# A change to a kernel

A Trainium2 kernel in raw Bass. Each change is traced through the code before it is run; then its result is given, and at the end why.

## The inputs

From the reference program:

~~~python
D_MODEL = 1024
BATCH = 1
SEQ = 256
DEPTH = 2
DEC_BATCH = 8
DEC_SEQ = 1
PAST_LEN = 2048
PAGE_SIZE = 128
D_MIX = D_MODEL
W_A = D_MIX // 2
RG_BLOCKS = 8
RG_BW = W_A // RG_BLOCKS
CONV_W = 4
RG_C = 8.0
W_B = D_MIX - W_A
HG_HEADS = 4
HG_DK = W_B // HG_HEADS
HG_DV = W_B // HG_HEADS
HK = HG_HEADS * HG_DK
HG_CHUNK = 64
D_IN = 2 * W_A + 2 * HK + 2 * W_B
D_FF = ((8 * D_MODEL // 3 + 255) // 256) * 256
N_EXPERTS = 8
TOP_K = 2
N_DENSE = (DEPTH + 1) // 2
N_MOE = DEPTH // 2
EPS = 1e-6
kernel_name = "hymba_style_rglru_hgrn2_moe_adaln_decode"
F32 = jnp.float32
_drawn_inputs = setup_inputs
def setup_inputs(seed: int = 0) -> dict:
    key = jax.random.key(seed)
    ks = iter(jax.random.split(key, 40))
    def nrm(shape, scale=1.0):
        return jax.random.normal(next(ks), shape, F32) * scale
    u = jax.random.uniform(next(ks), (DEPTH, W_A), F32, minval=0.9, maxval=0.999)
    s = u ** (1.0 / RG_C)
    rg_lambda = jnp.log(s) - jnp.log1p(-s)
    return {
        "x_prompt": nrm((BATCH, SEQ, D_MODEL)),
        "x_sample": nrm((DEC_BATCH, DEC_SEQ, D_MODEL)),
        "c_prompt": nrm((BATCH, D_MODEL)),
        "c_sample": nrm((DEC_BATCH, D_MODEL)),
        "state_rglru_h": nrm((DEPTH, DEC_BATCH, W_A)),
        "state_rglru_conv": nrm((DEPTH, DEC_BATCH, CONV_W - 1, W_A)),
        "state_hgrn": nrm((DEPTH, DEC_BATCH, HG_HEADS, HG_DK, HG_DV), 0.5),
        "mod_w": nrm((DEPTH, D_MODEL, 6 * D_MODEL), 0.5 * D_MODEL ** -0.5),
        "mod_b": nrm((DEPTH, 6 * D_MODEL), 0.02),
        "norm1_g": 1.0 + nrm((DEPTH, D_MODEL), 0.02),
        "norm2_g": 1.0 + nrm((DEPTH, D_MODEL), 0.02),
        "w_in": nrm((DEPTH, D_MODEL, D_IN), D_MODEL ** -0.5),
        "conv_w": nrm((DEPTH, CONV_W, W_A), CONV_W ** -0.5),
        "conv_b": nrm((DEPTH, W_A), 0.02),
        "rg_wa": nrm((DEPTH, RG_BLOCKS, RG_BW, RG_BW), RG_BW ** -0.5),
        "rg_ba": nrm((DEPTH, W_A), 0.02),
        "rg_wx": nrm((DEPTH, RG_BLOCKS, RG_BW, RG_BW), RG_BW ** -0.5),
        "rg_bx": nrm((DEPTH, W_A), 0.02),
        "rg_lambda": rg_lambda,
        "rg_out_g": 1.0 + nrm((DEPTH, W_A), 0.02),
        "hg_lb_logits": nrm((DEPTH, HK), 0.1),
        "hg_norm_g": 1.0 + nrm((DEPTH, W_B), 0.02),
        "w_out": nrm((DEPTH, D_MIX, D_MODEL), D_MIX ** -0.5),
        "ffn_w1": nrm((N_DENSE, D_MODEL, D_FF), D_MODEL ** -0.5),
        "ffn_w3": nrm((N_DENSE, D_MODEL, D_FF), D_MODEL ** -0.5),
        "ffn_w2": nrm((N_DENSE, D_FF, D_MODEL), D_FF ** -0.5),
        "router_w": nrm((N_MOE, D_MODEL, N_EXPERTS), D_MODEL ** -0.5),
        "moe_w1": nrm((N_MOE, N_EXPERTS, D_MODEL, D_FF), D_MODEL ** -0.5),
        "moe_w3": nrm((N_MOE, N_EXPERTS, D_MODEL, D_FF), D_MODEL ** -0.5),
        "moe_w2": nrm((N_MOE, N_EXPERTS, D_FF, D_MODEL), D_FF ** -0.5),
        "final_g": 1.0 + nrm((D_MODEL,), 0.02),
    }
def setup_inputs(seed=0):
    import zlib
    import numpy as np
    out = dict(_drawn_inputs(seed))
    spreads = {}
    factors = {'norm1_g': 2.754,
     'norm2_g': 4.389,
     'rg_ba': 8.0,
     'rg_bx': 6.847,
     'rg_out_g': 23.43,
     'hg_norm_g': 8.0,
     'final_g': 7.749}
    for name, (base, spread) in spreads.items():
        noise = np.random.default_rng([zlib.crc32(name.encode()), seed]).standard_normal(out[name].shape)
        drawn = base * np.exp(spread * noise) if base else spread * noise
        out[name] = __import__('jax').numpy.asarray(drawn.astype(out[name].dtype))
    for name, factor in factors.items():
        out[name] = (out[name] * factor).astype(out[name].dtype)
    return out
~~~

## The kernel

This version passes the check below. Parts that the changes do not touch are left out, as marked.

~~~python
import concourse.bass as bass
from concourse import mybir
from contextlib import ExitStack
D = 1024
T = 256
NS = 8
N = T + NS
P = 128
KC = D // P
L = 2
WA = 512
AC = WA // P
H = 4
U = 3072 // P
F = 2816
FC = F // P
NE = 8
CW = 4
EPS = 1e-6
COND = 1 + NS
STRIP = 32
LOT = 128
MAXLOTS = NE + 2 * N // (LOT + 1)
G = F // 256
R = 9
SLAB = 2048
LEVELS = 8
def trunk(nc, a, o):
    fp32 = mybir.dt.float32
    i32 = mybir.dt.int32
    u32 = mybir.dt.uint32
    ALU = mybir.AluOpType
    ACT = mybir.ActivationFunctionType
    AX = mybir.AxisListType
    ctx = ExitStack()
    with ctx:
        def sb(name, shape, dt=fp32):
            return ctx.enter_context(nc.sbuf_tensor(name, shape, dt))
# ... lines 39 to 44 stand in the diff
        hT = sb("hT", [P, KC, N])
        par_at = nc.sbuf_base
        par = sb("par", [P, 5 * P])
        modT = sb("modT", [P, L, 6 * KC, COND])
        u_at = nc.sbuf_base
        uT = sb("uT", [P, U * N])
        mixed = nc.sbuf_base
        AT = sb("AT", [P, 2, H, P])
        ATx = sb("ATx", [P, H, P])
        vtok = sb("vtok", [P, 2, H, P])
        S = sb("S", [P, NS * H, P])
        oT = sb("oT", [P, H, N])
        bT = sb("bT", [P, H, T])
        y_at = nc.sbuf_base
        assert 4 * 3 * SLAB <= y_at - mixed - 4 * H * (N + T)
        yT = sb("yT", [P, KC, N])
        kept = nc.sbuf_base
        xaP = sb("xaP", [P, AC, CW - 1 + T])
        gw = sb("gw", [P, 2, AC, P])
        mixed_end = nc.sbuf_base
        short = nc.sbuf_base
        ar = sb("ar", [P, 7 * H * N])
        mask = sb("mask", [P, LEVELS, P], mybir.dt.uint8)
        ident = sb("ident", [P, P])
        ones = sb("ones", [P, P])
        mean = {w: sb(f"mean{w}", [P, P]) for w in (D, WA, P)}
        before = sb("before", [P, P])
        rtr = sb("rtr", [P, KC, NE])
        rs = sb("rs", [P, N])
        modA = sb("modA", [P, KC, COND])
        cond_flat = sb("cond", [P, KC * COND + STRIP - COND])
        strips = sb("strips", [P, COND])
        picks = sb("picks", [P, 4 * COND])
        lb = sb("lb", [P, L, H])
        omlb = sb("omlb", [P, L, H])
        coef = sb("coef", [P, L, AC])
        sm = sb("sm", [P, 16, 16])
        iota = sb("iota", [P, P])
        outc = sb("outc", [P, 80])
        eps = sb("eps", [P, 1])
        ridx = sb("ridx", [P, 3, NE], u32)
        gsl = sb("gsl", [P, 3, 2])
        wts = sb("wts", [P, 3, 2])
        tab = sb("tab", [P, 8], i32)
        gain2 = sb("second_gain", [P, KC, COND])
        rtrA = sb("router_by_gain", [P, KC, NE])
        xsA = sb("samples_by_gain", [P, KC, NS])
        lgc = sb("logit_parts", [P, 28])
        beyond = sb("beyond_last_token", [P, 1])
        f32r = mybir.dt.float32r
        def split_at(name, n, offset, words):
            return [[nc.alloc_sbuf_tensor_at(f"{name}_{part}{i}", [P, words], f32r,
                                             offset=offset + 4 * words * (2 * i + x))
                     for i in range(n)] for x, part in enumerate(("hi", "lo"))]
# ... lines 99 to 104 stand in the diff
        rt_flat = nc.alloc_sbuf_tensor_at("routing", [P, 24 * 3 * NE], fp32, offset=mixed + 6 * 4 * SLAB)
        assert 6 * 4 * SLAB + 4 * 24 * 3 * NE <= mixed_end - mixed
        (aH,), (aL,) = split_at("act", 1, short, 512)
        yrows = nc.alloc_sbuf_tensor_at("y_rows", [P, D], fp32, offset=short + 4 * 1024)
        yH = nc.alloc_sbuf_tensor_at("y_hi", [P, D], f32r, offset=short + 4 * 1024)
        yL = nc.alloc_sbuf_tensor_at("y_lo", [P, D], f32r, offset=short + 4 * 4608)
        ygated = nc.alloc_sbuf_tensor_at("y_gated", [P, D], fp32, offset=short + 4 * 5632)
        placed = nc.alloc_sbuf_tensor_at("placed", [P, 3 * P], f32r, offset=short + 4 * 3840)
        slot_hit = nc.alloc_sbuf_tensor_at("slot_hit", [P, 2, 3, P], fp32, offset=short + 4 * 3072)
        lot_hit = nc.alloc_sbuf_tensor_at("lot_hit", [P, 3, 2, 2 * MAXLOTS], fp32, offset=short + 4 * 3840)
        passed = nc.alloc_sbuf_tensor_at("lots_passed", [P, 3, 2, MAXLOTS + 1], fp32, offset=short + 4 * 4000)
        own_lot = nc.alloc_sbuf_tensor_at("own_lot", [P, 3, 2, MAXLOTS], fp32, offset=short + 4 * 4096)
        zero_rows = nc.alloc_sbuf_tensor_at("zero_rows", [P, 512], fp32, offset=mixed + 4 * (4 * SLAB + KC * N))
        xr = nc.alloc_sbuf_tensor_at("x_rows", [P, 2, D], fp32, offset=u_at + 4 * 3072)
        x8 = nc.alloc_sbuf_tensor_at("x_sample_rows", [P, D], fp32, offset=h_at)
        gate_p = nc.alloc_sbuf_tensor_at("gate_row_spread", [P, D], fp32, offset=h_at + 4 * D)
        fg_row = nc.alloc_sbuf_tensor_at("final_gain_row", [P, D], fp32, offset=x_at + 4 * D)
        squared = [nc.alloc_sbuf_tensor_at(f"squared_rows{j}", [P, D], fp32, offset=u_at + 4 * D * j) for j in range(2)]
        gate_slot = nc.alloc_sbuf_tensor_at("gate_rows_slots", [P, D], fp32, offset=u_at + 8 * D)
        tb = nc.alloc_sbuf_tensor_at("lot_tables", [P, 96], fp32, offset=u_at + 4 * 6208)
        tbi = nc.alloc_sbuf_tensor_at("lot_indices", [P, 32], u32, offset=u_at + 4 * 6304)
        assert 4 * (4 * SLAB + KC * N) <= kept - mixed
        fhH, fhL, faH, faL = (nc.alloc_sbuf_tensor_at(name, [P, n, N], f32r, offset=at_) for name, n, at_ in (
            ("h_hi", KC, mixed + 16 * SLAB), ("h_lo", KC, h_at), ("ffn_act_hi", FC, u_at),
            ("ffn_act_lo", FC, short)))
        ps = [ctx.enter_context(nc.psum_tensor(f"ps{i}", [P, 512], fp32)) for i in range(8)]
# ... lines 131 to 134 left out
        modrow = hT[:, :, :].rearrange("p c n -> p (c n)")[:, 0:512].rearrange("p (i n) -> p i n", i=2)
# ... lines 136 to 176 left out
        IT = 4 * R
# ... lines 178 to 187 left out
        row_home = {"hT": modrow,
# ... lines 189 to 192 left out
        full = [sem(f"slot_full{i}") for i in range(R)]
        used = sem("slab_used")
# ... lines 195 to 211 left out
        s_hs = sem("h_samples_ready")
        s_h = sem("h_ready")
# ... lines 214 to 238 left out
        s_vp = sem("v_transposed")
        s_v = sem("vtok_ready")
        s_kx = sem("ke_exp")
        s_ke = sem("ke_ready")
        s_kp = sem("ke_transposed")
        s_keT = sem("keT_ready")
        s_sf = sem("final_state_psum")
        s_sfs = sem("final_state_ready")
        s_op = sem("o_psum")
        s_o = sem("o_evacuated")
        s_vb = sem("v_broadcast")
        s_vbd = sem("v_broadcast_used")
        s_vk = sem("v_times_k")
        s_qf = sem("sample_q_times_f")
        s_sr = sem("sample_rows_psum")
        s_sre = sem("sample_rows_copied")
        s_osp = sem("o_sample_psum")
        s_osd = sem("o_sample_ready")
        s_os = sem("o_squared")
        s_oms = sem("o_mean_square")
        s_ors = sem("o_rsqrt")
        s_y = sem("y_ready")
        s_wp = sem("w_out_psum")
        s_x1 = sem("residual_chunk")
        s_x = sem("x_updated")
# ... lines 264 to 269 stand in the diff
        s_fs = sem("ffn_silu")
        s_fa = sem("ffn_act")
        s_faH = sem("ffn_act_hi")
        s_faL = sem("ffn_act_lo")
        s_fx = sem("ffn_down_used")
        s_fd = sem("last_ffn_first_block")
        s_lg = sem("logits_psum")
        s_htp = sem("h2_transposed")
        s_htk = sem("h2_rows_ready")
        s_ra = sem("router_by_gain_ready")
        s_xsA = sem("samples_by_gain_ready")
        s_lgk = sem("logit_shift_psum")
        s_lgs = sem("logit_shift")
        s_h2z = sem("h2_sample_rows_cleared")
        s_red = sem("router_exp_in")
        s_re = sem("router_exp")
        s_msk = sem("choice_mask")
        s_rk = sem("ranks_psum")
        s_tab = sem("lot_table")
        s_sel = sem("lot_choice")
        s_pkT = sem("picked_rows_turned_psum")
        s_pkd = sem("picked_rows_landed")
        s_hst = sem("h2_rows_stored")
        s_tbl = sem("table_steps")
        s_xtp = sem("table_and_rows_psum")
# ... lines 295 to 341 left out
        def slots(eng, i):
            def at(t):
                s = t % R
                per = len(range(s, LS, R))
                eng.wait_ge(full[s], i * (16 * per) + 16 * (LOADS[s] + t // R + 1))
                return ring[:, s, :]
# ... lines 348 to 350 left out
        def _(sp):
            loads = iter(LOAD_ORDER)
            def load(src, key):
                assert next(loads) == key
                s, n, prev = SLOT[key]
                if prev is not None:
                    sp.wait_ge(used, USED[prev])
                w = src.shape[1] * src.shape[2]
                dst = ring[:, s, 0:w].rearrange("p (k n) -> p k n", k=src.shape[1])
                sp.dma_start(dst, src).then_inc(full[s], 16)
# ... lines 361 to 368 left out
            for j in range(EARLY_SLABS):
                load(a["w_in"][0, ORDER_SLABS[j]], ("w_in", 0, j))
# ... lines 371 to 383 left out
            for l in range(L):
                fours(BEFORE_IN[l])
                for j, g in enumerate(ORDER_SLABS):
                    if l or j >= EARLY_SLABS:
                        load(a["w_in"][l, g], ("w_in", l, j))
# ... lines 389 to 398 left out
            def lot_slabs(e, i, first_lot):
                last = [None] * R
                for t in range(LS):
                    last[t % R] = t
                cur = list(last)
                new = [False] * R
                for t, (kind, b, h) in enumerate(LOT_ORDER):
                    s = t % R
                    if new[s]:
                        sp.wait_ge(s_lo, i * LS + cur[s] + 1)
                    elif first_lot:
                        sp.wait_ge(used, USED[HELD[s]])
# ... lines 411 to 414 left out
                    dst = ring[:, s, :]
                    sp.dma_start(dst, src).then_inc(full[s], 16)
# ... lines 417 to 430 left out
        def _(pool):
# ... lines 432 to 458 left out
            pool.wait_ge(used, FFN)
# ... lines 460 to 500 left out
            for j in range(2):
                for t, rows in enumerate((xr[:, 0, :], xr[:, 1, :], x8[0:NS, :])):
# ... lines 503 to 515 left out
        def _(pe):
            uses = iter(USE_ORDER)
            mm = nc.tensor.matmul
            def slab():
                s, n, _ = SLOT[next(uses)]
                pe.wait_ge(full[s], 16 * n)
                return ring[:, s, :]
            def warm(count):
                for _ in range(count):
# ... lines 525 to 540 left out
            def project():
# ... lines 542 to 549 left out
                last.then_inc(used, 1)
                mods[0] += 1
            def early(pair, blocks):
                for j in blocks:
                    s, n, _ = SLOT["w_in", 0, j // 2]
                    pe.wait_ge(full[s], 16 * n)
                    w = ring[:, s, 0:SLAB].rearrange("p (k n) -> p k n", k=KC)
                    for k in (2 * pair, 2 * pair + 1):
                        pe.wait_ge(s_h, k + 1)
                        last = mm(ps[EARLY_BANKS[j]][:, 0:N], w[:, k, j % 2 * P:(j % 2 + 1) * P], hT[:, k, :],
                                  start=(k == 0), stop=(k == KC - 1))
                    if k == KC - 1:
                        last.then_inc(s_up if j % 2 == 0 else used, 1)
            begun_four = []
            def project_four(g, chunks=range(KC)):
                if chunks[0] == 0:
                    begun_four[:] = [slab()[:, 0:2048].rearrange("p (k n) -> p k n", k=KC) for _ in range(4)]
# ... lines 567 to 572 left out
                if k == KC - 1:
                    last.then_inc(used, 4)
# ... lines 575 to 619 left out
            for _ in range(EARLY_SLABS):
# ... lines 621 to 649 left out
            def shift_logits():
                pe.wait_ge(s_rtr, 16)
                pe.wait_ge(s_vk, NS * L)
                for k in range(KC):
                    last = mm(ps[LOGITS[2]][0:NE, SHIFT_AT:SHIFT_AT + COND], rtr[:, k, :], modT[:, 1, 3 * KC + k, :],
                              start=(k == 0), stop=(k == KC - 1))
                last.then_inc(s_lgk, 1)
            def chunk_logits(c):
                if c == 0:
                    pe.wait_ge(s_ra, 1)
                pe.wait_ge(s_x1, KC + c + 1)
                for t in range(2):
                    mm(ps[LOGITS[t]][:, 0:NE], xT[:, c, t * P:(t + 1) * P], rtrA[:, c, :],
                       start=(c == 0), stop=(c == KC - 1))
            def layer(l):
                for g in BEFORE_IN[l]:
                    project_four(g, range(FOUR_SPLIT, KC))
                begun = len(EARLY_BANKS) if l == 0 else 0
                for j in range(begun, U):
                    if j % 2 == 0:
                        w = slab()[:, 0:SLAB].rearrange("p (k n) -> p k n", k=KC)
                    if j == begun and begun:
                        pe.wait_ge(s_mod, 1)
                    if j >= 3:
                        pe.wait_ge(s_u, U * l + j - 2)
# ... lines 675 to 681 stand in the diff
                                  start=(k == 0), stop=(k == KC - 1))
                    last.then_inc(s_up if j % 2 == 0 else used, 1)
                    if j == 1:
                        for g in BEFORE_IN[l]:
                            turn_four(g)
                    if j - 1 in FOUR_AFTER[l]:
                        turn_four(FOUR_AFTER[l][j - 1])
                    if j == 11 and j in FOUR_AFTER[l]:
                        level(l, LEVEL_AFTER[j])
                        project_four(FOUR_AFTER[l][j])
                        continue
                    if j in FOUR_AFTER[l]:
                        pe.wait_ge(s_tg, 8 * (l + 1))
                        project_four(FOUR_AFTER[l][j])
                    if j == GATES_AFTER:
                        gates(l)
                    if j in LEVEL_AFTER:
                        level(l, LEVEL_AFTER[j])
                    if j in V_AFTER:
                        t = V_AFTER[j]
                        pe.wait_ge(s_u, U * l + 20)
                        pe.wait_ge(s_tg, 8 * (l + 1))
                        pe.wait_ge(s_v, 2 * l + t)
                        pe.wait_ge(s_mod, MODS_BEFORE_V[l])
                        for h in range(H):
# ... lines 707 to 790 left out
                for g in range(4):
                    w = slab()[:, 0:2048].rearrange("p (k n) -> p k n", k=KC)
                    for m in range(2):
# ... lines 794 to 803 left out
                        else:
                            last.then_inc(used, 1)
# ... lines 806 to 822 left out
            def products(out, x, xl, w, wl, start, stop):
                mm(out, x, w, start=start, stop=False)
                mm(out, x, wl, start=False, stop=False)
                return mm(out, xl, w, start=False, stop=stop)
            def dense():
                for d in range(FS):
                    slab()
                    pe.wait_ge(s_fwL, d + 1)
                    if d < 2 * G:
# ... lines 832 to 836 left out
                        w, wl = (y[d % 2][:, :].rearrange("p (k n) -> p k n", k=KC) for y in (wH, wL))
                        steps = [(k, m) for k in range(KC) for m in range(2)] if d == 0 else \
                            [(k, m) for m in range(2) for k in range(KC)]
                        for k, m in steps:
                            if d == 0 and m == 0:
                                pe.wait_ge(s_fhL, k + 2)
                            ms = slice(m * P, (m + 1) * P)
                            last = products(ps[g % 2 * 4 + x * 2 + m][:, 0:N], w[:, k, ms], wl[:, k, ms],
                                            fhH[:, k, :], fhL[:, k, :], k == 0, k == KC - 1)
                    else:
# ... lines 847 to 854 left out
                        w, wl = (y[d % 2][:, 0:(k1 - k0) * 256].rearrange("p (k n) -> p k n", k=k1 - k0)
                                 for y in (wH, wL))
                        for m in range(2):
                            ms = slice(m * P, (m + 1) * P)
                            if m and d == FS - 1:
                                last.then_inc(s_fd, 1)
                            for k in range(k0, k1):
                                last = products(ps[(q + 1) % 2 * 4 + m][:, 0:N], w[:, k - k0, ms],
                                                wl[:, k - k0, ms], faH[:, k, :], faL[:, k, :],
                                                k == 0, k == FC - 1)
                    last.then_inc(used, 1)
# ... lines 866 to 871 left out
            def keep_busy(bank, count):
                for _ in range(count):
                    mm(bank[:, 0:N], mean[D][:], xT[:, 0, :], start=True, stop=True)
            def turn_tokens(t, q, chunks=range(4)):
                for c in chunks:
                    pe.wait_ge(s_h, 2 * KC + 4 * q + c + 1)
                    last = nc.tensor.transpose(ps[2 + 2 * t + q][0:ROWS[t], c * P:(c + 1) * P],
                                               hT[:, 4 * q + c, t * P:t * P + ROWS[t]], ident[:])
                if c == 3:
                    last.then_inc(s_htp, 1)
            def route():
# ... lines 883 to 890 left out
                for t, at in enumerate(ROOT_AT):
# ... lines 892 to 922 left out
            def lot_table():
                pe.wait_ge(s_tbl, 1)
                for n, (t, j) in enumerate((t, j) for t in range(3) for j in range(2)):
# ... lines 926 to 939 left out
            def lot_products(i, first=False, final=False):
                for t, (kind, b, h) in enumerate(LOT_ORDER):
# ... lines 942 to 945 left out
                    if kind < 2:
                        if b >= 2 and h == 0:
                            pe.wait_ge(s_mua, i * NB + b - 1)
                        ks = SLAB // WIDE[b]
                        h_, l_ = (x[t % 3][:, :].rearrange("p (k n) -> p k n", k=ks) for x in (wH, wL))
                        for k in range(ks):
                            kk = h * ks + k
                            last = products(ps[2 * kind + b % 2][:, 0:WIDE[b]], hgH[:, kk, :], hgL[:, kk, :],
                                            h_[:, k, :], l_[:, k, :], kk == 0, kk == KC - 1)
                    else:
# ... lines 956 to 962 left out
                        for m, n in [(m, n) for n in range(2) for m in range(2)] if halves_last else \
# ... lines 964 to 966 left out
                            last = products(ps[4 + n][:, :], aH[:, js], aL[:, js],
# ... lines 968 to 971 left out
                    last.then_inc(used, 1)
# ... lines 973 to 1019 left out
        def _(act_):
# ... lines 1021 to 1035 left out
            def mod_row(count):
                for n in range(rowed[0], rowed[0] + count):
                    act_.wait_ge(used, USED["mod", MOD_ORDER[n]])
                    A(row_home["vtok"][:, n % 2, :], mod_rows(n), ACT.Copy).then_inc(s_mev, 1)
                rowed[0] += count
            def copy_rows(groups):
                for g in groups:
                    act_.wait_ge(used, USED["mod", FIRST + 4 * g + 3])
                    A(four_row(g), four_rows, ACT.Copy).then_inc(s_mev, 4)
            act_.wait_ge(s_dve0, 1)
            A(sm[:, 1, 0:8], sm[:, 0, 0:8], ACT.Exp, scale=-1.0)
            A(sm[:, 3, 0:8], sm[:, 2, 0:8], ACT.Exp).then_inc(s_act0, 1)
            act_.wait_ge(s_xT, 16)
            for c in range(KC):
                A(squares[0][:, c, :], xT[:, c, :], ACT.Square).then_inc(s_sq, 1)
            nc.scalar.preload_act_table_set(LN_EXP)
            mod_row(2)
            act_.wait_ge(s_ms, 1)
            rsqrt(rs[:, :], ps[NORM_BANK[0]][:, 0:N]).then_inc(s_rs, 1)
            def square(n, c):
                A(squares[n][:, c, :], xT[:, c, :], ACT.Square).then_inc(s_sq, 1)
            def add_shift(l, which, chunks=range(KC)):
                for c in chunks:
                    act_.wait_ge(s_hm, KC * (2 * l + which) + c + 1)
                    A(hT[:, c, 0:T], hT[:, c, 0:T], ACT.Identity, bias=modT[:, l, 3 * which * KC + c, 0:1])\
                        .then_inc(s_h, 1)
            add_shift(0, 0, (0, 1))
            mod_row(3)
            add_shift(0, 0, (2, 3))
# ... lines 1065 to 1077 stand in the diff
                def level_exp(v):
                    act_.wait_ge(s_ld, LEVELS * l + v)
                    A(LD[v % 2], LD[v % 2], ACT.Exp).then_inc(s_le, 1)
                for j in range(U):
                    grp, m = ORDER[j // 4], j % 4
                    bank = ps[EARLY_BANKS[j] if l == 0 and j < len(EARLY_BANKS) else U_BANKS[j % 3]]
                    if j % 2 == 0:
                        act_.wait_ge(s_up, (U // 2) * l + j // 2 + 1)
                    else:
                        act_.wait_ge(used, USED["w_in", l, j // 2])
                    if grp == 0:
                        ch(A(u[:, m, T:N], bank[:, T:N], ACT.Copy))
                        A(xaP[:, m, CW - 1:], bank[:, 0:T], ACT.Copy).then_inc(s_u, 1)
                    else:
# ... lines 1092 to 1097 stand in the diff
                        nc.scalar.preload_act_table_set("natural_log")
                    if j == 6:
                        act_.wait_ge(s_f, l + 1)
                        A(oT[:, :, 0:T], oT[:, :, 0:T], ACT.Ln)
                        A(bT[:, :, :], bT[:, :, :], ACT.Ln, scale=2.0 ** 66).then_inc(s_lnf, 1)
                        nc.scalar.preload_act_table_set("exp_and_others")
                    if j == 4 and l == 0:
                        gate_weights(0)
                    if j == 7:
                        act_.wait_ge(s_u, U * l + 8)
                        A(g2, QB, ACT.Tanh, scale=0.5).then_inc(s_tq, 1)
                    if j == 8:
                        act_.dma_start(S[:, :, :], a["state_hgrn"][l])\
                            .then_inc(s_S, 16)
                    if j == GATES_AFTER:
                        for i in range(8):
                            act_.wait_ge(s_gp, 8 * l + i + 1)
                            c, w = divmod(i, 2)
                            bias = sm[:, 4 + w, AC * l + c:AC * l + c + 1]
                            A((rg, ig)[w][:, c, :], ps[GATE_BANKS[i % 3]][:, 0:N], ACT.Tanh, bias=bias,
                              scale=0.5).then_inc(s_tg, 1)
                    if j == GATES_AFTER + 1:
                        act_.wait_ge(s_rdy, l + 1)
                        for c in range(AC):
                            A(mu[:, c, :], rg[:, c, :], ACT.Tanh, scale=coef[:, l, c:c + 1])
# ... lines 1123 to 1135 left out
                    if j in V_AFTER:
                        t = V_AFTER[j]
                        act_.wait_ge(s_vp, 2 * l + t + 1)
                        A(vtok[:, t, :, :], ps[7][:, :].rearrange("p (h e) -> p h e", h=H), ACT.Copy)\
# ... lines 1140 to 1150 left out
                ch(A(keT[:, 0], ps[4][:, :].rearrange("p (h e) -> p h e", h=H), ACT.Copy))
                A(keT[:, 1], ps[5][:, :].rearrange("p (h e) -> p h e", h=H), ACT.Copy).then_inc(s_keT, 1)
# ... lines 1153 to 1155 left out
                for r in range(2):
                    act_.wait_ge(s_sr, 2 * l + r + 1)
                    A(orow[:, r], ps[2 + r][:, :], ACT.Copy).then_inc(s_sre, 1)
                act_.wait_ge(s_sf, l + 1)
                A(sfin, ps[5][:, :], ACT.Copy).then_inc(s_sfs, 1)
                act_.wait_ge(s_op, l + 1)
                act_.wait_ge(s_gb, l + 1)
                A(oT[:, 0:2, 0:T], ps[0][:, :].rearrange("p (h t) -> p h t", h=2), ACT.Copy)
                ch(A(oT[:, 2:4, 0:T], ps[1][:, :].rearrange("p (h t) -> p h t", h=2), ACT.Copy))
                def scale_v(b):
# ... lines 1166 to 1168 left out
                    for h in range(H):
                        ins = A(vbk[b % 2][:, h, :], ps[5 - b % 2][:, h * P:(h + 1) * P], ACT.Copy,
# ... lines 1171 to 1222 left out
            def ffn_slab(d):
                s_, loads, width = FFN_SLOT[d]
                act_.wait_ge(full[s_], 16 * loads)
                if d >= 2:
                    act_.wait_ge(used, FFN + d - 1)
                A(wH[d % 2][:, 0:width], ring[:, s_, 0:width], ACT.Copy).then_inc(s_fwH, 1)
            layer(0)
            act_.wait_ge(s_hs, 1)
            A(fhH[:, :, T:N], hT[:, :, T:N], ACT.Copy).then_inc(s_fhH, 1)
            for c in range(KC):
                act_.wait_ge(s_hm, KC + c + 1)
                A(fhH[:, c, 0:T], hT[:, c, 0:T], ACT.Identity, bias=modT[:, 0, 3 * KC + c, 0:1]).then_inc(s_fhH, 1)
            copy_rows(BEFORE_FFN)
            for d in range(2, FS):
# ... lines 1237 to 1251 left out
                if d % 2 == 0 and 4 <= d <= 2 * G + 2:
                    g = d // 2 - 2
                    for m in range(2):
                        act_.wait_ge(s_fa, 2 * g + m + 1)
                        A(faH[:, 2 * g + m, :], fac[m], ACT.Copy).then_inc(s_faH, 1)
# ... lines 1257 to 1271 left out
            for n in range(6):
                q, t = divmod(n, 3)
                act_.wait_ge(s_htp, n + 1)
                A(h2R[0:ROWS[t], t, q * 512:(q + 1) * 512], ps[2 + 2 * t + q][0:ROWS[t], :], ACT.Copy).then_inc(s_htk, 1)
# ... lines 1276 to 1284 left out
            def rows_out(n):
# ... lines 1286 to 1288 left out
                A(dst[:, q * 512:(q + 1) * 512], ps[7][0:dst.shape[0], :], ACT.Copy).then_inc(s_xtr, 1)
            def lot_act(i, first, constant=True, final=False):
                slot = slots(act_, i)
                for t in range(first, LS):
                    w = slot(t)
                    act_.wait_ge(used, i * LS + SLABS + t - 2)
# ... lines 1295 to 1306 left out
                    if t in FORM_AT:
                        b = FORM_AT[t]
                        act_.wait_ge(used, i * LS + SLABS + LAST_SLAB[0, b] + 1)
# ... lines 1310 to 1345 left out
            for n, t in enumerate(FINAL_ORDER):
# ... lines 1347 to 1354 left out
            A(xr[:, 1, 0:512], xr[:, 1, 0:512], ACT.Copy, scale=rs_row[:, 1:2]).then_inc(s_fr, 1)
            act_.wait_ge(s_xg, 2)
            A(x8[0:NS, :], x8[0:NS, :], ACT.Copy, scale=rs_row[0:NS, 2:3]).then_inc(s_fr, 1)
# ... lines 1358 to 1366 left out
        def _(dve):
# ... lines 1368 to 1388 left out
            ch(tt(sm[:, 2, 0:4], l0, sm[:, 6, 0:4], ALU.subtract))
            tt(sm[:, 2, 4:8], l1, sm[:, 6, 0:4], ALU.subtract).then_inc(s_dve0, 1)
# ... lines 1391 to 1403 left out
            def first_modulate(c0, c1):
                c = slice(c0, c1)
                hs = hT[:, c, T:N]
# ... lines 1407 to 1413 left out
                for k in range(c0, c1):
                    stt(hT[:, k, 0:T], xT[:, k, 0:T], modA[:, k, 0:1], rs[:, 0:T], ALU.mult, ALU.mult).then_inc(s_hm, 1)
# ... lines 1416 to 1459 left out
            def low_part(c):
                dve.wait_ge(s_fhH, c + 2)
                stt(fhL[:, c, 0:T], hT[:, c, 0:T], modT[:, 0, 3 * KC + c, 0:1], fhH[:, c, 0:T].bitcast(fp32),
                    ALU.add, ALU.subtract).then_inc(s_fhL, 1)
            def modulate(l, which, gcol, feed=False):
                sc = modT[:, l, (3 * which + 1) * KC:(3 * which + 2) * KC, :]
                shf = modT[:, l, 3 * which * KC:(3 * which + 1) * KC, :]
                dve.wait_ge(s_mod, MODS_NEEDED[l][which])
                ch(stt(modA[:, :, :], sc, 1.0, wide(par[:, gcol + KC * l:gcol + KC * (l + 1)], COND),
                       ALU.add, ALU.mult))
                dve.wait_ge(s_rs, 3 * l + (1 if which == 0 else 3))
                hs = hT[:, :, T:N]
                ch(tt(hs, xT[:, :, T:N], rs[:, T:N].unsqueeze(1).broadcast_to([P, KC, NS]), ALU.mult))
                ch(tt(hs, hs, modA[:, :, 1:COND], ALU.mult))
                tt(hs, hs, shf[:, :, 1:COND], ALU.add).then_inc(s_hs, 1)
                dve.wait_ge(s_hs, 2 * l + which)
                for c in range(KC):
                    stt(hT[:, c, 0:T], xT[:, c, 0:T], modA[:, c, 0:1], rs[:, 0:T], ALU.mult, ALU.mult)\
                        .then_inc(s_hm, 1)
                    if feed and c == 1:
                        dve.wait_ge(s_fhH, 1)
                        tt(fhL[:, :, T:N], hT[:, :, T:N], fhH[:, :, T:N].bitcast(fp32), ALU.subtract)\
                            .then_inc(s_fhL, 1)
                    if feed and c >= 2:
                        low_part(c - 2)
            def residual(l, part, c, bank):
                gate = modT[:, l, (3 * part + 2) * KC + c, :]
                tmp = sm[:, 11, c % 2 * NS:(c % 2 + 1) * NS]
                tt(tmp, bank[:, T:N], gate[:, 1:COND], ALU.mult).then_inc(c_dve, 1)
                ch.n += 1
# ... lines 1490 to 1502 stand in the diff
                for h in range(H):
                    ins = ts(FB[:, h, :], FB[:, h, :], omlb[:, l, h:h + 1], lb[:, l, h:h + 1], ALU.mult, ALU.add)
                ch(ins)
                V.tensor_copy(fs, FB[:, :, T:N])
                ch(ts(oT[:, :, 0:T], FB[:, :, 0:T], 2.0 ** -60, None, ALU.max))
                ts(bT[:, :, :], FB[:, :, 0:T], 2.0 ** -60, None, ALU.min).then_inc(s_f, 1)
                ch(V.memset(AT[:, :, :, :], 0.0))
                dve.wait_ge(s_lnf, l + 1)
                ch(stt(oT[:, :, 0:T], bT[:, :, :], LN64, oT[:, :, 0:T], ALU.subtract, ALU.add))
                ch(ts(FB, FB, -1.0, 1.0, ALU.mult, ALU.add))
                for h in range(H):
                    ins = V.tensor_tensor_scan(bT[:, h, :], ones[:, 0:1].broadcast_to([P, T]), oT[:, h, 0:T],
# ... lines 1515 to 1520 stand in the diff
                    d4 = LD[v % 2].rearrange("p (n two i) -> p n two i", two=2, i=h2)
                    mid = b4[:, :, 0, h2 - 1:h2]
                    n = b4.shape[1]
                    midb = mid.broadcast_to([P, n, h2])
                    ch(tt(d4[:, :, 1, :], b4[:, :, 1, :], midb, ALU.subtract))
                    tt(d4[:, :, 0, :], midb, b4[:, :, 0, :], ALU.subtract).then_inc(s_ld, 1)
                def take(v):
                    dve.wait_ge(s_lp, (LEVELS + 1) * l + v + 1)
                    if l or v:
                        dve.wait_ge(s_lc, (LEVELS + 1) * l + v)
                    if v == LEVELS:
                        V.tensor_copy(ATx[:, :, :], ps[2][:, :].rearrange("p (h t) -> p h t", h=H))\
                            .then_inc(s_lc, 1)
                        return
                    for t in range(2):
                        ins = V.copy_predicated(AT[:, t], mask[:, v, :].unsqueeze(1).broadcast_to([P, H, P]),
                                                ps[2 + 2 * (v % 2) + t][:, :].rearrange("p (h t) -> p h t", h=H))
                    ins.then_inc(s_lc, 1)
                def level(v):
                    if v < LEVELS:
                        dve.wait_ge(s_lw, (LEVELS + 1) * l + v)
                        diff(v + 1)
                    h2 = 1 << (v - 1)
                    dve.wait_ge(s_le, LEVELS * l + v)
# ... lines 1545 to 1678 left out
                for c in range(KC):
# ... lines 1680 to 1693 left out
                    else:
                        dve.wait_ge(used, W_OUT[l] + c // 2 + 1)
# ... lines 1696 to 1708 left out
            def ffn_slab(d):
                s_, _, width = FFN_SLOT[d]
                dve.wait_ge(s_fwH, d + 1)
                tt(wL[d % 2][:, 0:width], ring[:, s_, 0:width], wH[d % 2][:, 0:width].bitcast(fp32),
                   ALU.subtract).then_inc(s_fwL, 1)
            def ffn_residual(q):
                for c in (2 * q, 2 * q + 1):
                    if q == 3 and c == 2 * q:
                        dve.wait_ge(s_fd, 1)
                    else:
                        dve.wait_ge(used, FFN + 2 * G + 3 * q + 3)
# ... lines 1720 to 1729 left out
            for d in range(2, FS):
                ffn_slab(d)
                if d % 2 and d <= 2 * G + 1:
                    g = d // 2 - 1
                    dve.wait_ge(used, FFN + 2 * g + 2)
# ... lines 1735 to 1739 left out
                if d % 2 == 0 and 4 <= d <= 2 * G + 2:
                    g = d // 2 - 2
                    for m in range(2):
                        dve.wait_ge(s_faH, 2 * g + m + 1)
                        tt(faL[:, 2 * g + m, :], fac[m], faH[:, 2 * g + m, :].bitcast(fp32), ALU.subtract)\
# ... lines 1745 to 1758 left out
            def split_lot_slab(i, t):
                w = slots(dve, i)(t)
                dve.wait_ge(s_hi, i * LS + t + 1)
                tt(wL[t % 3][:, :], w, wH[t % 3][:, :].bitcast(fp32), ALU.subtract).then_inc(s_lo, 1)
            def scale_chunks(chunks):
                for c in chunks:
                    stt(hT[:, c, 0:T], xT[:, c, 0:T], gain2[:, c, 0:1], rs[:, 0:T], ALU.mult, ALU.mult)\
# ... lines 1766 to 1769 left out
            hs = hT[:, :, T:N]
            ch(tt(hs, xsA[:, :, :], rs[:, T:N].unsqueeze(1).broadcast_to([P, KC, NS]), ALU.mult))
            tt(hs, hs, modT[:, 1, 3 * KC:4 * KC, 1:COND], ALU.add).then_inc(s_hs, 1)
            dve.wait_ge(s_hs, 2 * L - 1)
# ... lines 1774 to 1793 left out
            tt(rt[:, 19, :, 0], TOP[:, :, 1], TOP[:, :, 0], ALU.subtract).then_inc(s_red, 1)
# ... lines 1795 to 1807 left out
            ch(tt(OFF, OFF, EXT, ALU.subtract))
            ch(stt(T2, OFF, float(NE - 1), io8, ALU.add, ALU.subtract))
# ... lines 1810 to 1814 left out
            def gathered(n, q):
                dve.wait_ge(s_hgH, n * 2 + q + 1)
                ks = slice(4 * q, 4 * q + 4)
                tt(hgL[:, ks, :], ps[6 + q][:, :].rearrange("p (c j) -> p c j", c=4),
                   hgH[:, ks, :].bitcast(fp32), ALU.subtract).then_inc(s_hgL, 1)
# ... lines 1820 to 1826 left out
            def table(step):
                if step == 0:
# ... lines 1829 to 1835 left out
                    ch(tt(own_lot[:, :, :, :], passed[:, :, :, 0:MAXLOTS], passed[:, :, :, 1:], ALU.subtract))
# ... lines 1837 to 1872 left out
            def outputs(n):
                dve.wait_ge(used, n * LS + SLABS)
                dve.wait_ge(s_gsl, n * 16)
                dve.wait_ge(s_yst, n * 16)
                for m in range(2):
                    ms = slice(m * 512, (m + 1) * 512)
                    stt(yrows[:, ms], ps[4 + m][:, :], lot_wt, gate_slot[:, ms], ALU.mult, ALU.mult).then_inc(s_yt, 1)
            def lot_dve(i, first, final=False):
                for t in range(first, LS):
# ... lines 1882 to 1886 left out
                    if t in FORM_AT:
                        b = FORM_AT[t]
                        dve.wait_ge(s_mus, i * NB + b + 1)
                        dve.wait_ge(used, i * LS + SLABS + LAST_SLAB[1, b] + 1)
# ... lines 1891 to 1896 left out
                    if t in DOWN_AT:
                        b = DOWN_AT[t]
                        dve.wait_ge(s_aH, i * NB + b + 1)
                        tt(aL[:, 0:WIDE[b]], TURNED[b][:, 0:WIDE[b]], aH[:, 0:WIDE[b]].bitcast(fp32),
                           ALU.subtract).then_inc(s_aL, 1)
# ... lines 1902 to 1916 left out
            for m in range(2):
                ms = slice(m * 512, (m + 1) * 512)
                if m:
                    dve.wait_ge(used, final_lot * LS + LS + SLABS)
                stt(ygated[:, ms], ps[4 + m][:, :], lot_wt, gate_slot[:, ms], ALU.mult, ALU.mult).then_inc(s_yg, 1)
            for m in range(2):
                ms = slice(m * 512, (m + 1) * 512)
                dve.wait_ge(s_yh, m + 1)
                tt(yL[:, ms], ygated[:, ms], yH[:, ms].bitcast(fp32), ALU.subtract).then_inc(s_yl, 1)
            out_rows = (xr[:, 0], xr[:, 1], x8[0:NS])
            for q in range(2):
                qs = slice(q * 512, (q + 1) * 512)
                for n, t in enumerate(FINAL_ORDER):
# ... lines 1930 to 1960 left out
ROW_HOME = ("vtok", "vtok", "hT", "hT", "hT", "ar", "ar", "vtok", "vtok", "hT")
# ... lines 1962 to 1968 left out
U_BANKS = (0, 1, 6)
# ... lines 1970 to 1981 left out
def _orders():
# ... lines 1983 to 1985 left out
    early = [("w_in", 0, j) for j in range(EARLY_SLABS)]
    load = use[0:2] + early + use[2:]
    for l in range(L):
        mixer = mods(BEFORE_IN[l])
        for j in range(12):
            mixer += [("w_in", l, j)] + (mods((FOUR_AFTER[l][2 * j + 1],)) if 2 * j + 1 in FOUR_AFTER[l] else [])
        mixer += mods(AT_STATE[l] + AT_SQUARES[l] + AT_ROOTS[l]) + [("w_out", l, g) for g in range(4)]
        load += [key for key in mixer if key not in early]
        use += mixer
        if l == 0:
            ffn = [("ffn", d) for d in range(FS)]
            load += ffn[0:2] + mods(BEFORE_FFN) + ffn[2:]
            use += mods(BEFORE_FFN) + ffn
    return load, use
LOAD_ORDER, USE_ORDER = _orders()
USED = {key: n + 1 for n, key in enumerate(USE_ORDER)}
SLABS = len(USE_ORDER)
SLOT = {key: (n % R, n // R + 1, LOAD_ORDER[n - R] if n >= R else None) for n, key in enumerate(LOAD_ORDER)}
HELD = {n % R: LOAD_ORDER[n] for n in range(SLABS - R, SLABS)}
LOADS = [len(range(s, SLABS, R)) for s in range(R)]
W_OUT = tuple(USED["w_out", l, 0] - 1 for l in range(L))
FFN = USED["ffn", 0] - 1
FFN_SLOT = [SLOT["ffn", d][0:2] + (SLAB if d < 2 * G else 256 * (DOWN[(d - 2 * G) % 3][1] - DOWN[(d - 2 * G) % 3][0]),)
            for d in range(FS)]
ROWS = (P, P, NS)
LOGITS = (6, 7, 4)
FOUR_SPLIT = 4
SHIFT_AFTER = 5
SHIFT_AT, PROMPT_AT, SAMPLE_AT = 64, 34, 43
ROOT_AT = (32, 33, 42)
EARLY_TURNS = 3
# ... lines 2017 to 2022 stand in the diff
    order = []
    for b in range(NB):
        order += [(kind, b, h) for kind in range(2) for h in range(WIDE[b] * KC // SLAB)]
        if b:
            order += [(2, b - 1, h) for h in range(WIDE[b - 1] // 256)]
    return tuple(order + [(2, NB - 1, h) for h in range(WIDE[-1] // 256)])
LOT_ORDER = _lot_order()
assert len(LOT_ORDER) == 3 * G
LAST_SLAB = {(kind, b): t for t, (kind, b, _) in enumerate(LOT_ORDER)}
FORM_AT = {LAST_SLAB[1, b] + (2 if b < NB - 1 else 1): b for b in range(NB)}
TURN_AT = dict(FORM_AT)
TABLE_AT = {3: 0, 5: 1, 10: 2, 12: 3, 13: 4, 15: 5, 17: 6, 19: 7}
TABLE_TURN = 7
ROWS_AT = {11 + 2 * n: n for n in range(8)}
PLACE_AT = 16
FINAL_ORDER = (2, 0, 1)
FINAL_BANK = ((0, 1), (2, 3), (6, 7))
DOWN_AT = {min(t + 2, 3 * G - 1): b for t, b in TURN_AT.items()}
_OUTS = [("y_prompt", (1, T, D)), ("y_sample", (NS, 1, D)), ("conv_kept", (L, NS, CW - 2, WA)),
         ("vectors", (L, P, 80)), ("new_S_prompt", (L, P, H, P)), ("new_S_sample", (L, P, NS * H, P))]
def _slabs(np, w, width):
    lead, k, n = w.shape[:-2], w.shape[-2] // P, w.shape[-1] // width
    z = w.reshape(-1, k, P, n, width).transpose(0, 3, 2, 1, 4)
    return np.ascontiguousarray(z).reshape(lead + (n, P, k, width))
def _columns(np, x):
    return x.reshape(-1, P).T
def _laid_out(np, x):
    def lot_slabs(w):
        wide = _slabs(np, w[0, :, :, 0:512 * (F // 512)], 512).reshape(NE, F // 512, P, 2, SLAB).transpose(0, 1, 3, 2, 4)
        rest = _slabs(np, w[0, :, :, 512 * (F // 512):], F % 512)
        return np.concatenate([wide.reshape(NE, 2 * (F // 512), P, SLAB), rest.reshape(NE, 1, P, SLAB)], 1)
# ... lines 2054 to 2065 left out
    for i, name in enumerate(("rg_wa", "rg_wx")):
# ... lines 2067 to 2071 left out
    return {
# ... lines 2073 to 2080 left out
        "w_in": _slabs(np, x["w_in"], 256),
# ... lines 2082 to 2087 left out
        "moe_w2": x["moe_w2"][0].reshape(NE, G, 2, P, D).transpose(0, 1, 3, 2, 4).reshape(NE, G, P, SLAB),
# ... lines 2089 to 2110 left out
~~~

## The check

Each version is built for the chip and then run in the instruction-level simulator with its race detector on. The run must end, and the outputs must be finite and agree with the reference within bounds. A version can fail by a data race, a semaphore race, a deadlock, NaN or inf, wrong values, a read of memory that it has not written, or a refusal by the build. The simulator fills memory that was never written with NaN and refuses most reads of bytes that still belong to an earlier tile.

## Change 1, to the kernel above

~~~diff
--- before.py
+++ after.py
@@ -39,6 +39,7 @@
         def sem(name):
             return ctx.enter_context(nc.semaphore(name))
         ring = sb("ring", [P, R, SLAB])
+        ring_at = nc.sbuf_base - 4 * R * SLAB
         x_at = nc.sbuf_base
         xT = sb("xT", [P, KC, N])
         h_at = nc.sbuf_base
@@ -99,6 +100,11 @@
         assert 6 * 4 * SLAB <= mixed_end - mixed
         wH, wL = split_at("slab", 3, mixed, SLAB)
         (hH,), (hL,) = split_at("tokens", 1, short + 4 * 4608, 1024)
+        inL = nc.alloc_sbuf_tensor_at("in_slab_lo", [P, R, SLAB], f32r, offset=ring_at)
+        inH = [nc.alloc_sbuf_tensor_at(f"in_slab_hi{n}", [P, SLAB], f32r, offset=mixed + 4 * at_)
+               for n, at_ in enumerate((0, 2560, 2560 + SLAB))]
+        hinH = nc.alloc_sbuf_tensor_at("in_h_hi", [P, KC, N], f32r, offset=y_at)
+        hinL = nc.alloc_sbuf_tensor_at("in_h_lo", [P, KC, N], f32r, offset=short)
         h2R = nc.alloc_sbuf_tensor_at("h2_rows", [P, 3, D], fp32, offset=u_at)
         picked = nc.alloc_sbuf_tensor_at("picked_rows", [P, D], fp32, offset=u_at + 4 * 5184)
         sel = nc.alloc_sbuf_tensor_at("chosen", [P, 3, LOT], fp32, offset=short + 4 * 3072)
@@ -264,6 +270,10 @@
         s_oc = sem("vector_outputs")
         s_vec = sem("vector_outputs_stored")
         s_fhH = sem("h_hi")
+        s_ihH = sem("in_h_hi_ready")
+        s_ihL = sem("in_h_lo_ready")
+        s_iwH = sem("in_slab_hi_ready")
+        s_iwL = sem("in_slab_lo_ready")
         s_fhL = sem("h_lo")
         s_fwH = sem("ffn_slab_hi")
         s_fwL = sem("ffn_slab_lo")
@@ -675,7 +685,17 @@
                     elif j == 2:
                         pe.wait_ge(s_mod, MODS_BEFORE_IN[l])
                     ms = slice(j % 2 * P, (j % 2 + 1) * P)
-                    for k in range(KC):
+                    split = l and j // 2 in IN_SPLIT
+                    if split:
+                        n = j // 2 - IN_SPLIT[0]
+                        pe.wait_ge(s_ihL, 1)
+                        pe.wait_ge(s_iwL, n + 1)
+                        wh = inH[n][:, :].rearrange("p (k n) -> p k n", k=KC)
+                        wl = inL[:, SLOT["w_in", 1, j // 2][0], :].rearrange("p (k n) -> p k n", k=KC)
+                        for k in range(KC):
+                            last = products(ps[U_BANKS[j % 3]][:, 0:N], wh[:, k, ms], wl[:, k, ms],
+                                            hinH[:, k, :], hinL[:, k, :], k == 0, k == KC - 1)
+                    for k in () if split else range(KC):
                         if j == 0:
                             pe.wait_ge(s_h, KC * l + k + 1)
                         last = mm(ps[U_BANKS[j % 3]][:, 0:N], w[:, k, ms], hT[:, k, :],
@@ -1065,13 +1085,22 @@
             mod_row(3)
             add_shift(0, 0, (4, 5))
             add_shift(0, 0, (6, 7))
+            def in_slab_high(n):
+                s_, loads, _ = SLOT["w_in", 1, IN_SPLIT[n]]
+                act_.wait_ge(full[s_], 16 * loads)
+                A(inH[n][:, :], ring[:, s_, :], ACT.Copy).then_inc(s_iwH, 1)
             def layer(l):
                 if l:
                     act_.wait_ge(s_ms, 3 * l + 1)
                     rsqrt(rs[:, :], ps[NORM_BANK[2 * l]][:, 0:N]).then_inc(s_rs, 1)
                 if l:
+                    in_slab_high(0)
                     add_shift(l, 0)
                 copy_rows(BEFORE_IN[l])
+                if l:
+                    act_.wait_ge(s_hs, 2 * l)
+                    act_.wait_ge(s_h, KC * (l + 1))
+                    A(hinH[:, :, :], hT[:, :, :], ACT.Copy).then_inc(s_ihH, 1)
                 def store_states(l, i):
                     act_.dma_start(o["new_S_sample"][l, :, 2 * i * H:(2 * i + 2) * H, :],
                                    S[:, 2 * i * H:(2 * i + 2) * H, :]).then_inc(s_st if i < 2 else s_st2, 16)
@@ -1092,6 +1121,8 @@
                         A(u[:, 4 * grp + m, :], bank[:, 0:N], ACT.Copy).then_inc(s_u, 1)
                     if j in FOUR_AFTER[l]:
                         copy_rows((FOUR_AFTER[l][j],))
+                    if l and j in IN_HIGH_AFTER:
+                        in_slab_high(IN_HIGH_AFTER[j])
                     if j == 3:
                         act_.wait_ge(s_u, U * l + 4)
                         A(FB, FB, ACT.Exp, scale=-1.0).then_inc(s_fe, 1)
@@ -1490,13 +1521,23 @@
                 stt(xT[:, c, 0:T], bank[:, 0:T], gate[:, 0:1], xT[:, c, 0:T], ALU.mult, ALU.add)
                 dve.wait_ge(c_dve, ch.n)
                 return tt(xT[:, c, T:N], xT[:, c, T:N], tmp, ALU.add)
+            def in_slab_low(n):
+                s_ = SLOT["w_in", 1, IN_SPLIT[n]][0]
+                dve.wait_ge(s_iwH, n + 1)
+                tt(inL[:, s_, :], ring[:, s_, :], inH[n][:, :].bitcast(fp32), ALU.subtract).then_inc(s_iwL, 1)
             def layer(l):
                 if l:
                     modulate(l, 0, G1)
+                    in_slab_low(0)
+                    dve.wait_ge(s_ihH, 1)
+                    tt(hinL[:, :, :], hT[:, :, :], hinH[:, :, :].bitcast(fp32), ALU.subtract).then_inc(s_ihL, 1)
                 if BEFORE_IN[l]:
                     dve.wait_ge(s_mtr, FIRST + 4 * BEFORE_IN[l][-1] + 4)
                 for g in BEFORE_IN[l]:
                     mod_four(g)
+                if l:
+                    in_slab_low(1)
+                    in_slab_low(2)
                 dve.wait_ge(s_fe, l + 1)
                 ch(ts(FB, FB, 1.0, None, ALU.add))
                 ch(V.reciprocal(FB, FB))
@@ -1515,6 +1556,8 @@
                                                0.0, ALU.mult, ALU.add)
                 ins.then_inc(s_b, 1)
                 dve.wait_ge(s_b, l + 1)
+                if l:
+                    dve.wait_ge(used, USED["w_in", 1, IN_SPLIT[-1]])
                 def diff(v):
                     h2 = 1 << (v - 1)
                     b4 = bT[:, :, :].rearrange("p h (n two i) -> p (h n) two i", two=2, i=h2)
@@ -2017,6 +2060,8 @@
 EARLY_SCALED = 3
 WARM = (6, 3)
 BUSY = (1, 4)
+IN_SPLIT = (1, 2, 3)
+IN_HIGH_AFTER = {0: 1, 2: 2}
 WIDE = (512,) * (F // 512) + (F % 512,)
 NB = len(WIDE)
 def _lot_order():
~~~

### Trace

1. Hunks in diff order.
- `ring_at = nc.sbuf_base - 4 * R * SLAB` names the ring's start.
- New overlays: `inL` on `ring`, `inH[0..2]` at mixed words 0, 2560 and 4608, `hinH` at `y_at`, `hinL` at `short`.
- Semaphores `s_ihH`, `s_ihL`, `s_iwH`, `s_iwL`.
- PE: in layer 1, slabs 1 to 3 (j = 2..7) use `products` on split operands, in the same `U_BANKS`.
- ACT: `in_slab_high(0)` before `add_shift`, then the `hinH` copy of `hT`; `in_slab_high(1)` after j = 0 and `(2)` after j = 2.
- DVE: `in_slab_low(0..2)`, the `hinL` subtraction, and a wait on `used` before `diff`.
- Constants `IN_SPLIT` and `IN_HIGH_AFTER`.

2. Addresses, in words from `mixed`: AT 0..1024, ATx ..1536, vtok ..2560, S ..6656, oT ..7712, bT ..8736, yT ..10848 (`kept`). So `inH[0]` 0..2048 covers AT, ATx and `vtok[:, 0]`. `inH[1]` 2560..4608 and `inH[2]` 4608..6656 cover S exactly. `hinH` is 8*264 = 2112 words, 8736..10848, all of yT. `hinL` takes 2112 of the 7392 words of `ar`. The ring is 9*2048*4 = 73728 bytes, so `ring_at` is its start if `sb` adds no padding after it; 73728 is a multiple of 32.

3. Legality. ACT Copy and DVE subtract into f32r already feed `wH` and `wL`; `products` gets f32r on both sides. Its output is 264 fp32 columns, within one bank. `start` is k == 0 and `stop` is k == 7, so each group is opened and closed once. `products` is defined after `layer` in the text but is resolved when layer 1 runs. For l = 0, `split` is 0 and the old loop runs.

4. Does `inL`, written over the ring, race the loader? ACT waits `full[s_]` and reads, `s_iwH` reaches n+1, DVE writes in place, `s_iwL` reaches n+1, PE reads, and the slab's `used` allows the next load through `sp.wait_ge(used, USED[prev])`. The chain is closed. The in-place subtract has the same pattern for input and output.

5. Counts on `hT`. `s_h` is 8 after layer 0 and 16 after `add_shift(1, 0)`; ACT waits KC*2 = 16. `s_hs` is 1 after modulate(0, 1) and 2 after modulate(1, 0); ACT waits 2. DVE reads `hT` after `s_ihH` 1. These agree.

6. Can the order deadlock? DVE: modulate, low(0), hinL, mod_four, low(1), low(2), then `s_fe`. ACT's high(1) follows j = 0, which needs only `hT`. high(2) follows j = 2, which needs `s_ihL`, `s_iwL` 1 and `s_mod`, all given by DVE before low(2). PE j = 4 needs `s_iwL` 2 and j = 6 needs 3. Groups in `FOUR_AFTER` wait for `s_tg`, or come at 11, so no mod slabs sit between w_in 0 and 3. Nine loads before w_in(1, 3) is then, with one group of four before, an FFN slab, which has been used. No cycle is visible.

7. DVE's added wait for w_in(1, 3) precedes `diff(1)`. PE j = 7 needs ACT's j = 4 evacuation. ACT's j = 6 needs `s_f`, given before this wait. The values of `LEVEL_AFTER` and `GATES_AFTER` are left out; levels need `s_b`, which comes after ACT's j = 6, so only a level placed right at 6 would matter.

8. Is `inH[0]` destroyed by `V.memset(AT...)`? The memset follows `s_fe`, whose Exp at j = 3 follows ACT's wait on `USED["w_in", 1, 1]`. Slab 1 has been consumed. Closed.

9. Is S overwritten too early? The S load is at j = 8, after ACT has seen j = 8's `s_up`. Matmuls complete in program order, as the Trainium skill's TensorE page states, so j = 7 is done. Layer 0's stores from S were already overwritten by `wL[0]`, `wH[1]` and `wL[1]` at words 2048..8192 in the FFN, and ACT's layer 1 starts after `s_ms` 4, behind that FFN.

10. `hinL` in `ar`: the homes of `g2` and LD are left out, but `g2` is written at j = 7 after `used` for slab 3, and LD after the new wait. The homes of `fs` and of the mod rows ("vtok", "ar") are left out. `inH[0]` leaves `vtok[:, 1]` free, but nothing printed says which half the rows use.

11. Now `hinH`, 8736..10848. FFN users: `fhH` at 8192..10304, read by PE before `s_ms` 4. Another overlay exists: `zero_rows` at `mixed + 4 * (4 * SLAB + KC * N)`, words 8192+2112 = 10304 to 10816. It lies wholly inside yT, chunks 5 to 7, and therefore inside `hinH`.

12. When is `zero_rows` live? Its bytes are free of yT once w_out of layer 0 is done, which `used >= FFN` implies; the printed Pool line `pool.wait_ge(used, FFN)` asks for that. The filling and the DMAs reading it are left out. A DMA reads its source until its completion count, and on the DMA page only the full count says it ended. In the old code a guard could sit anywhere before the next writer of these words.

13. What orders ACT's `hinH` write after those reads? Its printed waits are `s_ms`, `full`, `s_hm`, `used`, `s_hs` and `s_h`. They lead back to PE, DVE, ACT and SP work on x, h and slabs; none is a completion of a Pool DMA. The change adds no wait for those reads, and it adds an overwrite, `hinH`, at the start of layer 1. The read being long finished in time is not an ordering.

14. Weighing: the ring, semaphore and deadlock questions close. The arithmetic is a split of the same product that leaves out low times low, so values should hold. The remaining open place is `hinH` over `zero_rows`, with no printed wait between the DMA reads of it and ACT's write; the unseen row homes come second and would also show as a race. The forecast is a data race, with doubt because a left-out guard may already stand before layer 1.

Verdict before the run: it fails with a data race (chance of passing: 42 in 100).

### Result

The version passed the check. It also gave the right result on a Trainium2 chip.

## Why change 1 passed

A near version deadlocked:

~~~text
DeadlockException: Deadlock detected!
simulate(): machine quiescent with 7 timeline(s) still parked — deadlock:
  Core 0: DVE waits for ACT, ACT waits for DVE.
  The program has branches, so an instruction said to be still to come may never run.
  Core 0: DVE is stuck at I-9574 (TensorTensor, kernel.py:1533): in_h_hi_ready (Sem182) is 0 and must be >= 1. ACT I-6882 (Activation, kernel.py:1103) would add 1, but comes 1 instruction after I-6881, where ACT is stuck.
[cut]
~~~

From that version to this one:

~~~diff
--- before.py
+++ after.py
@@ -1099,5 +1099,5 @@
                 copy_rows(BEFORE_IN[l])
                 if l:
-                    act_.wait_ge(s_hs, 2 * l + 1)
+                    act_.wait_ge(s_hs, 2 * l)
                     act_.wait_ge(s_h, KC * (l + 1))
                     A(hinH[:, :, :], hT[:, :, :], ACT.Copy).then_inc(s_ihH, 1)
~~~

The weakest point is the new handshake for `hinH`. ACT must copy `hT` after layer 1's modulation, while DVE stops at `dve.wait_ge(s_ihH, 1)` until that copy ends.

`s_hs` rises once per `modulate`. The printed `dve.wait_ge(s_hs, 2 * l + which)` gives 1 after layer 0's second modulation and 2 after layer 1's first. `dve.wait_ge(s_hs, 2 * L - 1)` gives 3 only for the routing modulation, after layer 1. With l = 1, `act_.wait_ge(s_hs, 2 * l)` asks for 2, which DVE supplies before its own wait. The `s_h` wait asks for 16, met once `add_shift(1, 0)` completes.

The near version asked for `2 * l + 1`, that is 3. The message shows the cycle: DVE is stuck at I-9574 with `in_h_hi_ready` at 0, and ACT I-6882, which would add 1, lies one instruction behind stuck I-6881. The message does not name I-6881's semaphore, but the `s_hs` wait stands in front of the copy and is the only line that differs from the version that passed. The third increment comes later on the DVE queue than `dve.wait_ge(s_ihH, 1)`, where DVE is stuck.

The rule comes from the code: where the waiter's peer supplies the count, a wait must ask for a count that the peer reaches before it blocks on the waiter.

The trace in hindsight. The forecast went wrong in steps 13 and 14. Step 11 correctly places `zero_rows` at words 10304 to 10816, inside `hinH`. Step 13 then says of the printed waits that "none is a completion of a Pool DMA", goes on as if no order existed, and step 14 turns that into a race. The lines that fill and read `zero_rows`, and any wait for those DMAs, are not printed. The overlap showed only a question, and a missing order was assumed. The passing version reports no such race; which line orders these accesses remains unseen.

Step 5 had the deciding count right: `s_hs` is 2 after modulate(1, 0), and ACT waits for 2. Step 6 listed the DVE order but did not join it to that count. The printed `2 * L - 1` wait showed that a request for 3 would close the cycle, so this was the most fragile new wait.

Step 6 also states that groups of `FOUR_AFTER` come at 11 or behind `s_tg`. The code supports that form, though the table's keys are not printed.

To carry over. When a new copy is inserted between two engines that already share a cumulative semaphore, count its increments per call and check that the awaited value is reached before the other engine blocks on the copy. An overlay whose users are not printed is a doubt, not a finding.
